# A change to a kernel

A Trainium2 kernel in raw Bass. Each change is traced through the code before it is run; then its result is given, and at the end why.

## The inputs

From the reference program:

~~~python
D_MODEL = 1024
BATCH = 1
SEQ = 1024
DEPTH = 1
HEAD_DIM = 64
N_Q_HEADS = D_MODEL // HEAD_DIM
N_KV_HEADS = N_Q_HEADS // 4
GQA_GROUP = N_Q_HEADS // N_KV_HEADS
ATTN_WIDTH = N_Q_HEADS * HEAD_DIM
KV_WIDTH = N_KV_HEADS * HEAD_DIM
WINDOW = 128
BLOCK = 128
CONV_WIDTH = D_MODEL
CONV_K = 3
D_FF = -(-8 * D_MODEL // (3 * 256)) * 256
SPLIT_SIZES = (ATTN_WIDTH, KV_WIDTH, KV_WIDTH, CONV_WIDTH, CONV_WIDTH, CONV_WIDTH, D_MODEL, D_MODEL)
IN_WIDTH = sum(SPLIT_SIZES)
SPLIT_POINTS = np.cumsum(SPLIT_SIZES)[:-1].tolist()
ALPHA = (2.0 * DEPTH) ** 0.25
BETA = (8.0 * DEPTH) ** -0.25
LN_EPS = 1e-5
NEG_INF = -1e30
kernel_name = "hybrid_shortconv_swa_sink_alibi_deepnorm"
_drawn_inputs = setup_inputs
def setup_inputs(seed: int = 0) -> dict:
    key = jax.random.key(seed)
    ks = jax.random.split(key, 13)
    f32 = jnp.float32
    x = jax.random.normal(ks[0], (BATCH, SEQ, D_MODEL), f32)
    w_in = jax.random.normal(ks[1], (DEPTH, D_MODEL, IN_WIDTH), f32) * D_MODEL ** -0.5
    conv_w = jax.random.normal(ks[2], (DEPTH, CONV_K, CONV_WIDTH), f32) * CONV_K ** -0.5
    attn_sinks = jax.random.normal(ks[3], (DEPTH, N_Q_HEADS), f32) * 0.5
    w_out = jax.random.normal(ks[4], (DEPTH, D_MODEL, D_MODEL), f32) * (D_MODEL ** -0.5 * BETA)
    ln1_g = 1.0 + 0.02 * jax.random.normal(ks[5], (DEPTH, D_MODEL), f32)
    ln1_b = 0.02 * jax.random.normal(ks[6], (DEPTH, D_MODEL), f32)
    w_gate = jax.random.normal(ks[7], (DEPTH, D_MODEL, D_FF), f32) * D_MODEL ** -0.5
    w_up = jax.random.normal(ks[8], (DEPTH, D_MODEL, D_FF), f32) * D_MODEL ** -0.5
    w_down = jax.random.normal(ks[9], (DEPTH, D_FF, D_MODEL), f32) * (D_FF ** -0.5 * BETA)
    ln2_g = 1.0 + 0.02 * jax.random.normal(ks[10], (DEPTH, D_MODEL), f32)
    ln2_b = 0.02 * jax.random.normal(ks[11], (DEPTH, D_MODEL), f32)
    return {"x": x, "w_in": w_in, "conv_w": conv_w, "attn_sinks": attn_sinks, "w_out": w_out,
            "ln1_g": ln1_g, "ln1_b": ln1_b, "w_gate": w_gate, "w_up": w_up, "w_down": w_down,
            "ln2_g": ln2_g, "ln2_b": ln2_b}
def setup_inputs(seed=0):
    import zlib
    import numpy as np
    out = dict(_drawn_inputs(seed))
    spreads = {}
    factors = {'attn_sinks': 7.906, 'ln2_g': 2.923, 'ln2_b': 2.83}
    for name, (base, spread) in spreads.items():
        noise = np.random.default_rng([zlib.crc32(name.encode()), seed]).standard_normal(out[name].shape)
        drawn = base * np.exp(spread * noise) if base else spread * noise
        out[name] = __import__('jax').numpy.asarray(drawn.astype(out[name].dtype))
    for name, factor in factors.items():
        out[name] = (out[name] * factor).astype(out[name].dtype)
    return out
~~~

## The kernel

This version passes the check below. Parts that the changes do not touch are left out, as marked.

~~~python
from contextlib import ExitStack
import numpy as np
import concourse.bass as bass
from concourse import mybir
F32 = mybir.dt.float32
F32R = mybir.dt.float32r
ALU = mybir.AluOpType
ACT = mybir.ActivationFunctionType
AX_X = mybir.AxisListType.X
P = 128
D = 1024
S = 1024
DT = D // P
HALF = 512
HD = 64
NQ, NKV = 16, 4
G = NQ // NKV
NB = S // P
DFF = 2816
FT = DFF // P
NG = FT // 2
ALPHA = 2.0 ** 0.25
EPS = 1e-5
NEG = -1e30
SCALE = HD ** -0.5
COL_Q, COL_K, COL_V = 0, D, D + NKV * HD
COL_CB = COL_V + NKV * HD
COL_CC, COL_CH, COL_GC, COL_GA = (COL_CB + D * n for n in (1, 2, 3, 4))
PRO_TILES = 4
TILES = [("q", 0), ("q", 1), ("ga", 0), ("ga", 1)] + [(x, j) for j in (0, 1) for x in ("cc", "ch", "gc", "cb")]
PRO_UNITS = [(0, 0), (1, 0), (0, 1), (1, 1), (2, 0), (2, 1), (3, 0), (3, 1)]
NT = len(TILES)
IN_TILES = PRO_TILES + NKV * NT
OUT_TILES = 2 * DT
COLS = {"q": COL_Q, "ga": COL_GA, "cc": COL_CC, "ch": COL_CH, "cb": COL_CB, "gc": COL_GC}
# ... lines 36 to 48 left out
STEPS = head_schedule()
WARM = [26, 4, 4, 4, 0]
LAST = [("unit", 0), ("rows", 0), ("unit", 1), ("silu", 0), ("rows", 1), ("unit", 2), ("rows", 2), ("unit", 3),
        ("silu", 1)] + [("rows", i) for i in range(3, NB)]
SOFT = 8
def turned(n, kb):
    return 0 if n == 0 else 2 * n - 1 + kb
NTURN = 2 * NB - 1
def build(nc, x, w_in, conv_w, sinks, w_out, ln1_g, ln1_b, w_gate, w_up, w_down, ln2_g, ln2_b, out):
    ctx = ExitStack()
    with ctx:
        def sem(name):
            return ctx.enter_context(nc.semaphore(name))
        def sb(stack, name, shape, dt=F32):
            return stack.enter_context(nc.sbuf_tensor(name, shape, dt))
        act_hi = sb(ctx, "act_hi", [P, DT, S], F32R)
        act_lo = sb(ctx, "act_lo", [P, DT, S], F32R)
        res = sb(ctx, "res", [P, DT, S])
# ... lines 67 to 76 left out
        inv = sb(ctx, "inv", [P, NB // 2])
# ... lines 78 to 83 left out
        with ExitStack() as st:
# ... lines 85 to 100 left out
            yc = sb(st, "yc", [P, S])
            tgc = sb(st, "tgc", [P, S])
            o_lo = sb(st, "o_lo", [HD, G * P])
            o_sum = sb(st, "o_sum", [P, 2, P])
            mx = sb(st, "mx", [P, G])
# ... lines 106 to 113 left out
        with ExitStack() as st:
            acc = sb(st, "acc", [P, HALF])
            sq_acc = sb(st, "sq_acc", [P, 2, HALF])
            sq = sb(st, "sq", [P, 2, HALF])
# ... lines 118 to 135 left out
        ps = ctx.enter_context(nc.psum_tensor("ps", [P, 8, HALF], F32))
        SCORE, TURN, OUT = 3, 5, 7
# ... lines 138 to 141 left out
        tables = sem("tables")
        x_turned, x_hi_s, x_lo_s = sem("x_turned"), sem("x_hi_done"), sem("x_lo_done")
        w_hi_s, w_lo_s = sem("w_hi_done"), sem("w_lo_done")
        unit_s = sem("unit_done")
        k_copied, v_copied, v_turned, v_kept = sem("k_copied"), sem("v_copied"), sem("v_turned"), sem("v_kept")
        prep_act, prep_dve = sem("head_prep_act"), sem("head_prep_dve")
        q_hi_s, q_lo_s = sem("q_hi_done"), sem("q_lo_done")
# ... lines 149 to 154 left out
        m_hi_s, m_lo_s, xsum_s = sem("m_hi_done"), sem("m_lo_done"), sem("x_sum_done")
        out_s, res_s = sem("out_unit_done"), sem("res_tile_done")
        acc_s, cen_s, sq_s = sem("channel_sum_step"), sem("centred"), sem("squared")
        even_s, odd_s, stat_s = sem("even_squares_step"), sem("odd_squares_step"), sem("stat_done")
# ... lines 159 to 170 left out
        def half(h):
            return slice(h * HALF, (h + 1) * HALF)
        def blk(n):
            return slice(n * P, (n + 1) * P)
        def fp(ap):
            return ap.bitcast(F32)
        def unit_bank(u):
            return u % 3
        def consumed(k, u):
            kind, j = TILES[u // 2]
            h = u % 2
            if kind == "q":
                return q_lo_s, 8 * k + 4 * j + 2 * h + 2
            if kind == "ga":
                return ga_s, 4 * k + 2 * j + h + 1
            if kind == "cc":
                return cc_s, 4 * k + 2 * j + h + 1
            if kind == "gc":
                return gc_s, 4 * k + 2 * j + h + 1
            return conv_s, 24 * k + 12 * j + (4 * h + 1 if kind == "ch" else 11 + h)
        def ffn_raw(s):
            return raw_b[:, s] if s < 2 else raw[:, s - 2] if s < 4 else raw_d[:, s - 4]
        def ffn_hi(s):
            return w_hi_b[:, s] if s < 2 else w_hi[:, s - 2] if s < 4 else wd_hi[:, s - 4]
        def ffn_lo(s):
            return w_lo_b[:, s] if s < 2 else w_lo[:, s - 2] if s < 4 else wd_lo[:, s - 4]
        def out_slot(v):
            return 4 + v % 2 if v in (10, 11, 14, 15) else 2 + v % 2
        def out_slot_free(v):
            return v - 1 if v < 10 else DT if v < 12 else v - 3
        def out_hi(v):
            hi = ffn_hi(out_slot(v))
            return hi if v not in (10, 11, 14, 15) else hi.rearrange("p (t c) -> p t c", c=P)
        def out_lo(v):
            lo = ffn_lo(out_slot(v))
            return lo if v not in (10, 11, 14, 15) else lo.rearrange("p (t c) -> p t c", c=P)
        OB = 4
        MEAN, VAR, INV = 6, 7, 5
        ROW_BANKS = [4, 6, 4, 6, 0, 2, 4, 6]
        def row_out(i):
            return raw_b[:, i % 4].rearrange("p t c -> p (t c)") if i % 4 < 2 else raw_d[:, i % 4 - 2]
        def row_banks(i):
            return ps[:, ROW_BANKS[i]:ROW_BANKS[i] + 2, :]
        @block.sync
        def _(sp):
            def load_w(tile_slot, w, col):
                src = w[0, :, bass.ds(col, P)].rearrange("(t p) c -> p t c", p=P)
                sp.dma_start(raw[:, tile_slot], src).then_inc(w_in_s[tile_slot], 16)
            for i in range(NB):
                sp.dma_start(xs[:, i, :], x[0, blk(i), :]).then_inc(x_in[i], 16)
                if i in (0, 3):
                    load_w(i // 3, w_in, COL_K + P * (i // 3))
            with nc.allow_non_contiguous_dma(reason="per-channel parameters, loaded once"):
                sp.dma_start(snk[:], sinks[0:1, :].partition_broadcast(P)).then_inc(params_in, 16)
                for t in range(3):
                    sp.dma_start(cw[:, :, t], conv_w[0, t].rearrange("(m p) -> p m", p=P)).then_inc(params_in, 16)
                for dst, src in ((lng, ln1_g), (lnb, ln1_b)):
                    sp.dma_start(dst[:], src[0].rearrange("(m p) -> p m", p=P)).then_inc(params_in, 16)
            for t in (2, 3):
                sp.wait_ge(w_lo_s, t - 1)
                load_w(t % 2, w_in, COL_V + P * (t - 2))
            with sp.Fori(0, NKV) as k:
                for i, (kind, j) in enumerate(TILES):
                    sp.wait_ge(w_lo_s, k * NT + (PRO_TILES + i - 1))
                    load_w(i % 2, w_in, k * (2 * P) + (COLS[kind] + P * j))
            def load_ffn(g, s):
                if s < 4:
                    w = (w_gate, w_up)[s % 2]
                    src = w[0, :, bass.ds(g * (2 * P) + P * (s // 2), P)].rearrange("(t p) c -> p t c", p=P)
                else:
                    src = w_down[0, bass.ds(g * (2 * P) + P * (s - 4), P), :]
                sp.dma_start(ffn_raw(s), src).then_inc(fw_in[s], 16)
            for v in range(OUT_TILES):
                sp.wait_ge(w_lo_s, IN_TILES + v - 1)
                load_w(v % 2, w_out, P * (v % DT))
                if v == DT:
                    sp.wait_ge(merge_s, 2 * NKV)
                    load_ffn(0, 0)
                    load_ffn(0, 1)
            for s in (2, 3):
                sp.wait_ge(w_lo_s, IN_TILES + OUT_TILES - 3 + s)
                load_ffn(0, s)
            sp.wait_ge(out_s, OUT_TILES)
# ... lines 254 to 272 left out
        def _(pool):
# ... lines 274 to 291 left out
            def low_part(count, slot):
                pool.wait_ge(w_hi_s, count)
                pool.tensor_tensor(w_lo[:, slot], raw[:, slot], fp(w_hi[:, slot]), ALU.subtract).then_inc(w_lo_s, 1)
            for t in range(6):
                low_part(t + 1, t % 2)
            def merge(k, h):
                pool.wait_ge(conv_s, k * 24 + (23 + h))
                pool.wait_ge(o_s, k * (3 * NB) + (3 * NB // 2) * (h + 1))
                both = res[:, bass.ds(k * 2, 2), half(h)]
                pool.tensor_tensor(both, both, tga[:, :, half(h)], ALU.add).then_inc(merge_s, 1)
            with pool.Fori(0, NKV) as k:
# ... lines 303 to 307 left out
            def ffn_low_part(g, s):
                pool.wait_ge(fw_hi_s, g * 6 + (s + 1))
                pool.tensor_tensor(ffn_lo(s), ffn_raw(s), fp(ffn_hi(s)), ALU.subtract).then_inc(fw_lo_s, 1)
            def channel_sum(q, m):
                if m == 0:
                    return
                pool.wait_ge(res_s, OB + DT * q + m + 1)
                first = res[:, 0, half(q)] if m == 1 else acc[:]
                if m == 1:
                    if q:
                        pool.wait_ge(stat_s, 1)
                else:
                    pool.wait_ge(acc_s, 7 * q + m - 1)
                pool.tensor_tensor(acc[:], first, res[:, m, half(q)], ALU.add).then_inc(acc_s, 1)
            def even_squares(q):
                for m in (2, 4, 6):
                    pool.wait_ge(sq_s, 8 * q + m + 1)
                    if m > 2:
                        pool.wait_ge(even_s, 3 * q + m // 2 - 1)
                    pool.tensor_tensor(sq_acc[:, 0], sq_acc[:, 0], sq[:, 0], ALU.add).then_inc(even_s, 1)
            def out_low_part(v):
                pool.wait_ge(w_hi_s, IN_TILES + v + 1)
                pool.tensor_tensor(out_lo(v), raw[:, v % 2], fp(out_hi(v)), ALU.subtract).then_inc(w_lo_s, 1)
            for v in range(DT):
# ... lines 332 to 364 left out
        def _(act):
            def high_part(landed, slot, free, count):
                act.wait_ge(w_in_s[slot], landed)
                if free is not None:
                    act.wait_ge(free, count)
                act.activation(w_hi[:, slot], raw[:, slot], ACT.Copy).then_inc(w_hi_s, 1)
            def x_high(i):
                act.wait_ge(x_turned, i + 1)
                st, cg = i // 2, i % 2
                act.activation(act_hi[:, 4 * cg:4 * cg + 4, blk(st)],
                               ps[:, 4 + i % 4, :].rearrange("p (c s) -> p c s", c=4), ACT.Copy).then_inc(x_hi_s, 1)
            for i in range(16):
                x_high(i)
                if i == 1:
                    high_part(16, 0, None, 0)
                if i == 7:
                    high_part(16, 1, None, 0)
            for n, (t, h) in enumerate(PRO_UNITS):
                act.wait_ge(unit_s, n + 1)
                bank = ps[:, unit_bank(n + 1), :]
                if t < 2:
                    act.wait_ge(x_lo_s, 16)
                    for e in range(2):
                        for to in range(2):
                            act.activation(res[to * HD:(to + 1) * HD, 2 * (2 * t + e), half(h)],
                                           bank[e * HD:(e + 1) * HD, :], ACT.Copy).then_inc(k_copied, 1)
                else:
                    i = n - 4
                    if i >= 2:
                        act.wait_ge(v_turned, i - 1)
                    act.activation(yc[:, half(i % 2)], bank, ACT.Copy).then_inc(v_copied, 1)
                if (t, h) in ((0, 1), (1, 1), (2, 1)):
                    high_part(16 * ((t + 2) // 2 + 1), t % 2, unit_s, n + 1)
            act.wait_ge(v_kept, 8)
            with act.Fori(0, NKV) as k:
                high_part(k * (16 * NT // 2) + 16 * ((PRO_TILES + 1) // 2 + 1), 1, unit_s,
                          k * (2 * NT) + 2 * PRO_TILES)
                act.activation(ks_hi[:], res[:, bass.ds(k * 2, 1), :].rearrange("p a s -> p (a s)"), ACT.Copy).then_inc(prep_act, 1)
                act.activation(vs[:, :, 0:HD],
                               res[:, bass.ds(k * 2 + 1, 1), 0:NB * HD].rearrange("p a (b d) -> p (a b) d", b=NB),
                               ACT.Copy).then_inc(prep_act, 1)
                for step, n in STEPS:
                    if step == "unit":
                        kind, j = TILES[n // 2]
                        h = n % 2
                        bank = ps[:, unit_bank(n), :]
                        done = k * (2 * NT) + (2 * PRO_TILES + n + 1)
                        if kind in ("q", "ga", "cc", "gc"):
                            act.wait_ge(unit_s, done)
                        if kind == "q":
                            for e in range(2):
                                rows = slice(e * HD, (e + 1) * HD)
                                act.activation(q_st[rows, 2 * j + e, half(h)], bank[rows, :],
                                               ACT.Copy).then_inc(q_hi_s, 1)
                        elif kind == "ga":
                            act.activation(tga[:, j, half(h)], bank, ACT.Tanh, scale=0.5).then_inc(ga_s, 1)
                        elif kind == "cc":
                            if j:
                                act.wait_ge(conv_s, k * 24 + 12)
                            act.activation(ccs[:, half(h)], bank, ACT.Copy).then_inc(cc_s, 1)
                        elif kind == "gc":
                            if j:
                                act.wait_ge(conv_s, k * 24 + 10)
                            act.activation(tgc[:, half(h)], bank, ACT.Tanh, scale=0.5).then_inc(gc_s, 1)
                        if h == 1 and n < 2 * NT - 1:
                            i = n // 2
                            high_part(k * (16 * NT // 2) + 16 * ((PRO_TILES + i + 2) // 2 + 1), i % 2, unit_s, done)
                    elif step == "scores":
                        lo = P if n == 0 else 0
                        act.wait_ge(soft_s, k * (SOFT * NB) + (SOFT * n + 5))
                        act.activation(sink_e[:], sink_d[:], ACT.Exp).then_inc(exp_s, 1)
                        for g in range(G):
                            act.activation(prob[:, g, lo:], prob[:, g, lo:], ACT.Exp, bias=neg_m[:, g:g + 1],
                                           accum_out=rsum[:, g:g + 1]).then_inc(exp_s, 1)
                    elif step == "turn":
                        for kb in range(1 if n == 0 else 0, 2):
                            i = k * NTURN + (turned(n, kb) + 1)
                            act.wait_ge(turn_s, i)
                            act.activation(pt_hi[:, kb], ps[:, TURN + kb, :], ACT.Copy).then_inc(pt_hi_s, 1)
                    else:
                        act.wait_ge(values_s, k * NB + (n + 1))
                        if n:
                            act.wait_ge(o_s, k * (3 * NB) + 3 * n)
                        act.activation(o_lo[:], ps[HD:P, OUT, :], ACT.Copy).then_inc(olo_s, 1)
                act.wait_ge(merge_s, k * 2 + 1)
            for h in range(2):
                act.wait_ge(merge_s, 2 * (NKV - 1) + h + 1)
                for m in range(DT):
                    if (h, m) == (0, 1):
                        high_part(16 * ((IN_TILES + 1) // 2 + 1), 1, unit_s, 2 * IN_TILES)
                    act.activation(m_hi[h][:, m], res[:, m, half(h)], ACT.Copy, scale=0.5).then_inc(m_hi_s, 1)
            def ffn_high_part(g, s, free, count):
                act.wait_ge(fw_in[s], (g + 1) * 16)
                act.wait_ge(free, count)
                act.activation(ffn_hi(s), ffn_raw(s), ACT.Copy).then_inc(fw_hi_s, 1)
            def squares(q, ms=range(DT)):
                for m in ms:
                    act.wait_ge(cen_s, 8 * q + m + 1)
                    if m >= 2 and 3 * q + (m - 2) // 2:
                        act.wait_ge((even_s, odd_s)[m % 2], 3 * q + (m - 2) // 2)
                    dst = sq_acc[:, m] if m < 2 else sq[:, m % 2]
                    act.activation(dst, res[:, m, half(q)], ACT.Square).then_inc(sq_s, 1)
            def root(q):
                act.wait_ge(stat_s, 3 * q + 2)
                act.activation(std[:], ps[:, VAR, 0:4], ACT.Sqrt, bias=eps[:]).then_inc(std_s, 1)
            def norm_high(q, ms):
                for m in ms:
                    act.wait_ge(norm_s, 8 * q + m + 1)
                    act.activation(act_hi[:, m, half(q)], res[:, m, half(q)], ACT.Identity,
                                   bias=lnb[:, m:m + 1]).then_inc(n_hi_s, 1)
            def out_high_part(v):
                act.wait_ge(w_in_s[v % 2], 16 * ((IN_TILES + v) // 2 + 1))
                act.wait_ge(out_s, out_slot_free(v))
                act.activation(out_hi(v), raw[:, v % 2], ACT.Copy).then_inc(w_hi_s, 1)
            act.wait_ge(params_in, 16 * 6)
            for v in range(2, 12):
# ... lines 481 to 494 left out
            def silu(g, h, t):
                act.wait_ge(f_s, g * 8 + (4 * h + 2 * t + 1))
                if h:
                    act.wait_ge(hid_s, g * 12 + (3 * t + 1))
                act.activation(tanh_g[:, t], ps[:, 2 * t, :], ACT.Tanh, scale=0.5).then_inc(silu_s, 1)
                act.wait_ge(hid_s, g * 12 + (6 * h + 3 * t + 2))
                act.activation(hid_hi[:, t, half(h)], hid[:, t], ACT.Copy, scale=0.5).then_inc(silu_s, 1)
            squares(1)
            silu(0, 0, 0)
# ... lines 504 to 518 left out
            def row_centre(i):
                act.wait_ge(bn_s, 4 * i + 3)
                act.activation(std2[:, i % 2:i % 2 + 1], mv[:, i % 2, 1:2], ACT.Sqrt, bias=eps[:]).then_inc(std2_s, 1)
                act.wait_ge(bn_s, 4 * i + 4)
                if i >= 4:
                    act.wait_ge(stored[i % 4], 16 * (i // 4))
                for bs in ((0, 2),) if i < NB - 1 else ((0, 1), (1, 2)):
                    cols = slice(bs[0] * HALF, bs[1] * HALF)
                    act.activation(row_out(i)[:, cols].rearrange("p (b s) -> p b s", s=HALF),
                                   row_banks(i)[:, bs[0]:bs[1]], ACT.Identity,
                                   bias=neg_mean[:, i % 2:i % 2 + 1]).then_inc(rcen_s, 1)
            for step, n in LAST:
                if step == "silu":
                    silu(NG - 1, 1, n)
                elif step == "rows":
                    row_centre(n)
        @block.vector
        def _(dve):
            dve.wait_ge(tables, 13)
            for i in range(16):
                dve.wait_ge(x_hi_s, i + 1)
                st, cg = i // 2, i % 2
                dst = (slice(None), slice(4 * cg, 4 * cg + 4), blk(st))
                dve.tensor_tensor(act_lo[dst], ps[:, 4 + i % 4, :].rearrange("p (c s) -> p c s", c=4),
                                  fp(act_hi[dst]), ALU.subtract).then_inc(x_lo_s, 1)
            for i in range(4):
                j, h = i // 2, i % 2
                dve.wait_ge(v_turned, i + 1)
                src = ps[:, 3 + i % 2, :].rearrange("p (b e d) -> p e b d", b=4, e=2)
                for e in range(2):
                    dst = res[:, 2 * (2 * j + e) + 1, 4 * HD * h:4 * HD * (h + 1)].rearrange("p (b d) -> p b d", b=4)
                    dve.tensor_copy(dst, src[:, e]).then_inc(v_kept, 1)
            dve.wait_ge(params_in, 16 * 6)
            with dve.Fori(0, NKV) as k:
                def prep_done(n):
                    dve.wait_ge(prep_dve, k * 9 + n)
                dve.wait_ge(prep_act, k * 2 + 1)
                dve.tensor_tensor(ks_lo[:], res[:, bass.ds(k * 2, 1), :].rearrange("p a s -> p (a s)"),
                                  fp(ks_hi[:]), ALU.subtract).then_inc(prep_dve, 1)
                dve.wait_ge(prep_act, k * 2 + 2)
                dve.tensor_tensor(vs[:, :, HD:2 * HD],
                                  res[:, bass.ds(k * 2 + 1, 1), 0:NB * HD].rearrange("p a (b d) -> p (a b) d", b=NB),
                                  fp(vs[:, :, 0:HD]), ALU.subtract).then_inc(prep_dve, 1)
                for g in range(G):
                    dve.scalar_tensor_tensor(out=bias[:, g], in0=negdist[:], scalar=slope[:, g:g + 1], in1=mask[:],
# ... lines 564 to 569 left out
                def conv_done(j, n):
                    if 12 * j + n:
                        dve.wait_ge(conv_s, k * 24 + (12 * j + n))
                def unit(n):
                    kind, j = TILES[n // 2]
                    h = n % 2
                    bank = ps[:, unit_bank(n), :]
                    done = k * (2 * NT) + (2 * PRO_TILES + n + 1)
                    cols = half(h)
                    if kind == "q":
                        for e in range(2):
                            rows, other = slice(e * HD, (e + 1) * HD), slice((1 - e) * HD, (2 - e) * HD)
                            dve.wait_ge(q_hi_s, k * 8 + (4 * j + 2 * h + 2))
                            dve.tensor_tensor(q_st[other, 2 * j + e, cols], bank[rows, :],
                                              fp(q_st[rows, 2 * j + e, cols]), ALU.subtract).then_inc(q_lo_s, 1)
                    elif kind == "ch":
                        dve.wait_ge(unit_s, done)
                        dve.wait_ge(cc_s, k * 4 + (2 * j + h + 1))
                        conv_done(j, 4 * h)
                        dve.tensor_tensor(u_pad[:, 2 + h * HALF:2 + (h + 1) * HALF], bank, ccs[:, cols],
                                          ALU.mult).then_inc(conv_s, 1)
                        conv_done(j, 4 * h + 1)
                        dve.tensor_scalar(yc[:, cols], u_pad[:, h * HALF:(h + 1) * HALF], cwc[:, j, 0:1], None,
                                          ALU.mult).then_inc(conv_s, 1)
                        for t in (1, 2):
                            conv_done(j, 4 * h + 1 + t)
                            dve.scalar_tensor_tensor(out=yc[:, cols], in0=u_pad[:, h * HALF + t:(h + 1) * HALF + t],
                                                     scalar=cwc[:, j, t:t + 1], in1=yc[:, cols], op0=ALU.mult,
                                                     op1=ALU.add).then_inc(conv_s, 1)
                    elif kind == "gc":
                        dve.wait_ge(gc_s, k * 4 + (2 * j + h + 1))
                        conv_done(j, 8 + h)
                        dve.scalar_tensor_tensor(out=yc[:, cols], in0=tgc[:, cols], scalar=1.0, in1=yc[:, cols],
                                                 op0=ALU.add, op1=ALU.mult).then_inc(conv_s, 1)
                    elif kind == "cb":
                        dve.wait_ge(unit_s, done)
                        conv_done(j, 10 + h)
                        dve.tensor_tensor(res[:, bass.ds(k * 2 + j, 1), cols].rearrange("p a s -> p (a s)"), bank,
                                          yc[:, cols], ALU.mult).then_inc(conv_s, 1)
                def soft_done(n, step):
                    if SOFT * n + step:
                        dve.wait_ge(soft_s, k * (SOFT * NB) + (SOFT * n + step))
# ... lines 612 to 624 left out
                def normalise(n):
                    lo = P if n == 0 else 0
                    dve.wait_ge(exp_s, k * (5 * NB) + (5 * n + 5))
                    dve.tensor_tensor(rden[:], rsum[:], sink_e[:], ALU.add).then_inc(soft_s, 1)
                    soft_done(n, 6)
                    dve.reciprocal(rden[:], rden[:]).then_inc(soft_s, 1)
                    soft_done(n, 7)
                    dve.tensor_tensor(prob[:, :, lo:], prob[:, :, lo:],
                                      rden[:].rearrange("p (g o) -> p g o", o=1).broadcast_to([P, G, 2 * P - lo]),
                                      ALU.mult).then_inc(soft_s, 1)
                def gate_attention(n):
                    def o_done(i):
                        if 3 * n + i:
                            dve.wait_ge(o_s, k * (3 * NB) + (3 * n + i))
                    dve.wait_ge(olo_s, k * NB + (n + 1))
                    o_done(0)
                    o_ps = ps[0:HD, OUT, :].rearrange("p (j e q) -> p e j q", j=2, e=2)
                    lo = o_lo[:].rearrange("p (j e q) -> p e j q", j=2, e=2)
                    for e in range(2):
                        dve.tensor_tensor(o_sum[e * HD:(e + 1) * HD], o_ps[:, e], lo[:, e], ALU.add).then_inc(o_s, 1)
                    o_done(2)
                    dve.wait_ge(ga_s, k * 4 + 4)
# ... lines 647 to 664 left out
            def mixer_low(h, m):
                dve.wait_ge(m_hi_s, DT * h + m + 1)
                dve.scalar_tensor_tensor(out=m_lo[h][:, m], in0=res[:, m, half(h)], scalar=0.5,
                                         in1=fp(m_hi[h][:, m]), op0=ALU.mult, op1=ALU.subtract).then_inc(m_lo_s, 1)
            def x_sum(h, m):
                dve.wait_ge(m_lo_s, DT * h + m + 1)
                dve.tensor_tensor(res[:, m, half(h)], fp(act_hi[:, m, half(h)]), fp(act_lo[:, m, half(h)]),
                                  ALU.add).then_inc(xsum_s, 1)
            def centre(q):
                def odd_squares(m):
                    dve.wait_ge(sq_s, 8 * q + m + 1)
                    if m > 3:
                        dve.wait_ge(odd_s, 3 * q + m // 2 - 1)
                    dve.tensor_tensor(sq_acc[:, 1], sq_acc[:, 1], sq[:, 1], ALU.add).then_inc(odd_s, 1)
                dve.wait_ge(stat_s, 3 * q + 1)
                for m in range(DT):
                    tile = res[:, m, half(q)]
                    dve.tensor_tensor(tile, tile, ps[:, MEAN, :], ALU.subtract).then_inc(cen_s, 1)
                    if m == 5:
# ... lines 684 to 686 left out
            def invert(q):
                dve.wait_ge(std_s, q + 1)
                dve.reciprocal(inv[:], std[:]).then_inc(inv_s, 1)
            def norm_low(q, m):
                dve.wait_ge(n_hi_s, 8 * q + m + 1)
                dve.scalar_tensor_tensor(out=act_lo[:, m, half(q)], in0=res[:, m, half(q)], scalar=lnb[:, m:m + 1],
                                         in1=fp(act_hi[:, m, half(q)]), op0=ALU.add,
                                         op1=ALU.subtract).then_inc(n_lo_s, 1)
            def normalise_half(q, ms):
                dve.wait_ge(stat_s, 3 * q + 3)
                dve.wait_ge(sq_s, 8 * q + 8)
                for m in ms:
                    tile = res[:, m, half(q)]
                    dve.scalar_tensor_tensor(out=tile, in0=tile, scalar=lng[:, m:m + 1], in1=ps[:, INV, :],
                                             op0=ALU.mult, op1=ALU.mult).then_inc(norm_s, 1)
                    if m > ms[0]:
                        norm_low(q, m - 1)
                norm_low(q, ms[-1])
            def scale_residual(q):
                dve.wait_ge(n_lo_s, 8 * q + 8)
                for m in range(DT):
                    dve.tensor_scalar(res[:, m, half(q)], res[:, m, half(q)], lnb[:, m:m + 1], ALPHA,
                                      ALU.add, ALU.mult).then_inc(scaled_s, 1)
            dve.memset(acc[:], 0.0).then_inc(res_s, OB)
            for m in range(DT):
                mixer_low(0, m)
            for v in range(OUT_TILES):
                h, m = v // DT, v % DT
                if h == 0:
                    x_sum(0, m)
                dve.wait_ge(out_s, v + 1)
                dve.wait_ge(xsum_s, DT * 2 if h else 2 * m + 1)
                dve.scalar_tensor_tensor(out=res[:, m, half(h)], in0=res[:, m, half(h)], scalar=ALPHA,
                                         in1=ps[:, v % OB, :], op0=ALU.mult, op1=ALU.add).then_inc(res_s, 1)
                if h == 0:
                    mixer_low(1, m)
                    x_sum(1, m)
                if v == DT + 1:
                    dve.wait_ge(res_s, OB + DT)
                    centre(0)
                if v == DT + 3:
                    invert(0)
# ... lines 729 to 732 left out
            def hidden(g, h, t):
# ... lines 734 to 742 left out
                dve.scalar_tensor_tensor(out=hid_lo[:, t, half(h)], in0=hid[:, t], scalar=0.5,
                                         in1=fp(hid_hi[:, t, half(h)]), op0=ALU.mult,
                                         op1=ALU.subtract).then_inc(hid_s, 1)
            dve.wait_ge(res_s, OB + OUT_TILES)
            centre(1)
            hidden(0, 0, 0)
# ... lines 749 to 753 left out
            def add_down(g, v):
                h, m = v // DT, v % DT
                dve.wait_ge(d_s, g * 16 + (v + 1))
                dve.tensor_tensor(res[:, m, half(h)], res[:, m, half(h)], ps[:, 4 + v % 4, :],
                                  ALU.add).then_inc(add_s, 1)
            with dve.Fori(0, NG - 1) as g:
# ... lines 760 to 767 left out
            def row_stats(i):
                k = i % 2
                for b in range(2):
                    dve.wait_ge(ot_s, 2 * i + b + 1)
                    dve.bn_stats(bn[:, k, b], row_banks(i)[:, b]).then_inc(bn_s, 1)
                dve.wait_ge(bn_s, 4 * i + 2)
                dve.bn_aggr(mv[:, k], bn[:, k].rearrange("p b s -> p (b s)")).then_inc(bn_s, 1)
                dve.wait_ge(bn_s, 4 * i + 3)
                dve.tensor_scalar(neg_mean[:, k:k + 1], mv[:, k, 0:1], -1.0, None, ALU.mult).then_inc(bn_s, 1)
            def row_scale(i):
                k = i % 2
                dve.wait_ge(std2_s, i + 1)
                dve.reciprocal(inv2[:, k:k + 1], std2[:, k:k + 1]).then_inc(inv2_s, 1)
                dve.wait_ge(inv2_s, i + 1)
                for b in range(1 if i < NB - 1 else 2):
                    cols = slice(0, D) if i < NB - 1 else half(b)
                    dve.wait_ge(rcen_s, i + b + 1)
                    dve.scalar_tensor_tensor(out=row_out(i)[:, cols], in0=row_out(i)[:, cols],
                                             scalar=inv2[:, k:k + 1], in1=ln2_rows[:, 0, cols], op0=ALU.mult,
                                             op1=ALU.mult).then_inc(rgam_s, 1)
# ... lines 788 to 798 left out
        def _(pe):
            def product(bank, w_h, w_l, a_hi, a_lo, tiles, ready=None):
                for t in range(tiles):
                    if ready is not None:
                        ready(t)
                    pe.matmul(bank, w_h(t), a_hi(t), start=(t == 0), stop=False)
                    pe.matmul(bank, w_h(t), a_lo(t), start=False, stop=False)
                    last = pe.matmul(bank, w_l(t), a_hi(t), start=False, stop=(t == tiles - 1))
                return last
            def project(slot, h, bank, ready=None):
                return product(ps[:, bank, :], lambda t: w_hi[:, slot, t], lambda t: w_lo[:, slot, t],
                               lambda t: act_hi[:, t, half(h)], lambda t: act_lo[:, t, half(h)], DT, ready)
            pe.wait_ge(tables, 2)
            def warm_up(n):
                for _ in range(n):
                    pe.transpose(ps[:, 3, 0:P], ident[:], ident[:])
            def turn_x(i):
                st, cg = i // 2, i % 2
                pe.wait_ge(x_in[st], 16)
                if i >= 4:
                    pe.wait_ge(x_lo_s, i - 3)
                for c in range(4):
                    last = pe.transpose(ps[:, 4 + i % 4, blk(c)], xs[:, st, blk(4 * cg + c)], ident[:])
                last.then_inc(x_turned, 1)
            def turn_v(i):
                pe.wait_ge(v_copied, i + 1)
                if i >= 2:
                    pe.wait_ge(v_kept, 2 * (i - 1))
                for b in range(4):
                    last = pe.transpose(ps[:, 3 + i % 2, blk(b)], yc[:, (i % 2) * HALF + b * P:(i % 2) * HALF + (b + 1) * P],
                                        ident[:])
                last.then_inc(v_turned, 1)
            def weave(at, ready=None):
                def hook(t):
                    if ready is not None:
                        ready(t)
                    if t in at:
                        at[t]()
                return hook
            warm_up(WARM[0])
            for i in range(8):
                turn_x(i)
                if i % 2:
                    warm_up(WARM[1 + i // 2])
            turns = [{4: lambda: turn_x(8), 5: lambda: turn_x(9), 7: lambda: turn_x(10)},
                     {0: lambda: turn_x(11), 2: lambda: turn_x(12), 3: lambda: turn_x(13),
                      5: lambda: turn_x(14), 6: lambda: turn_x(15)}]
            for n, (t, h) in enumerate(PRO_UNITS):
                pe.wait_ge(w_lo_s, t + 1)
                if n >= 3:
                    if n - 3 < 4:
                        pe.wait_ge(k_copied, 4 * (n - 2))
                    else:
                        pe.wait_ge(v_copied, n - 6)
                hook = weave(turns[n] if n < 2 else {},
                             (lambda c: pe.wait_ge(x_lo_s, 7 + c // 4)) if n == 0 else None)
                if n > 0:
                    pe.wait_ge(x_lo_s, 16 if h else 8)
                project(t % 2, h, unit_bank(n + 1), hook).then_inc(unit_s, 1)
                if n >= 5:
                    turn_v(n - 5)
            turn_v(3)
            pe.wait_ge(v_kept, 8)
            with pe.Fori(0, NKV) as k:
                for step, n in STEPS:
                    if step == "unit":
                        if n % 2 == 0:
                            pe.wait_ge(w_lo_s, k * NT + (PRO_TILES + n // 2 + 1))
                        if n == 2:
                            pe.wait_ge(prep_dve, k * 9 + 1)
                        if n >= 3:
                            pe.wait_ge(*consumed(k, n - 3))
                        project((n // 2) % 2, n % 2, unit_bank(n)).then_inc(unit_s, 1)
                    elif step == "scores":
                        if n == 0:
                            pe.wait_ge(prep_dve, k * 9 + 2)
                            pe.wait_ge(q_lo_s, k * 8 + 8)
                        else:
                            pe.wait_ge(soft_s, k * (SOFT * NB) + (SOFT * (n - 1) + 1))
                        keys = slice(max(n - 1, 0) * P, (n + 1) * P)
                        for g in range(G):
                            dst = scores_ps[:, g, (P if n == 0 else 0):]
                            pe.matmul(dst, q_st[:, g, blk(n)], ks_hi[:, keys], start=True, stop=False)
                            last = pe.matmul(dst, q_st[:, g, blk(n)], ks_lo[:, keys], start=False, stop=True)
                        last.then_inc(scores_s, 1)
                    elif step == "turn":
                        pe.wait_ge(soft_s, k * (SOFT * NB) + (SOFT * n + SOFT))
# ... lines 886 to 904 left out
                pe.wait_ge(o_s, k * (3 * NB) + (3 * NB - 1))
            def mean(q):
                pe.wait_ge(acc_s, 7 * (q + 1))
                pe.matmul(ps[:, MEAN, :], mean_of[:], acc[:], start=True, stop=True).then_inc(stat_s, 1)
            def variance(q):
                pe.wait_ge(even_s, 3 * (q + 1))
                pe.wait_ge(odd_s, 3 * (q + 1))
                for b in range(4):
                    for part in range(2):
                        last = pe.matmul(ps[:, VAR, b:b + 1], sq_acc[:, part, blk(b)], mean_of[:, 0:1],
                                         start=(part == 0), stop=(part == 1))
                last.then_inc(stat_s, 1)
            def spread(q):
                pe.wait_ge(inv_s, q + 1)
                for b in range(4):
                    last = pe.matmul(ps[:, INV, blk(b)], inv[:, b:b + 1].broadcast_to([P, P]), ident[:],
                                     start=True, stop=True)
                last.then_inc(stat_s, 1)
            def project_out(h, v, w, bank, at={}):
                pe.wait_ge(w_lo_s, v + (IN_TILES + 1))
                pe.wait_ge(res_s, v + 1)
                return product(ps[:, bank, :], lambda t: out_hi(w)[:, t], lambda t: out_lo(w)[:, t],
                               lambda t: m_hi[h][:, t], lambda t: m_lo[h][:, t], DT,
                               weave(at, lambda t: pe.wait_ge(m_lo_s, DT * h + t + 1))).then_inc(out_s, 1)
            with pe.Fori(0, DT // OB) as i:
                for e in range(OB):
                    project_out(0, i * OB + e, e, e)
            for v in range(DT, 2 * DT):
                project_out(1, v, v, v % OB, {DT + 1: {0: lambda: mean(0)}, DT + 3: {7: lambda: variance(0)},
                                              DT + 4: {4: lambda: spread(0)}}.get(v, {}))
            def gate_up(g, h, s, ready=None):
                if h == 0:
                    pe.wait_ge(fw_lo_s, g * 6 + (s + 1))
                w_h, w_l = ffn_hi(s), ffn_lo(s)
                product(ps[:, s, :], lambda t: w_h[:, t], lambda t: w_l[:, t],
                        lambda t: act_hi[:, t, half(h)], lambda t: act_lo[:, t, half(h)], DT,
                        ready).then_inc(f_s, 1)
            def down(g, h, m):
                v = h * DT + m
                if m == 0:
                    pe.wait_ge(fw_lo_s, g * 6 + 6)
                    pe.wait_ge(hid_s, g * 12 + 6 * (h + 1))
                if v >= 4:
                    pe.wait_ge(add_s, g * 16 + (v - 3))
                product(ps[:, 4 + v % 4, :], lambda t: wd_hi[:, t, blk(m)], lambda t: wd_lo[:, t, blk(m)],
                        lambda t: hid_hi[:, t, half(h)], lambda t: hid_lo[:, t, half(h)], 2).then_inc(d_s, 1)
            head_hooks = {0: {4: lambda: mean(1)}, 2: {1: lambda: variance(1), 5: lambda: spread(1)}}
            for s in range(4):
                pe.wait_ge(res_s, OUT_TILES + s + 1)
                gate_up(0, 0, s, weave(head_hooks.get(s, {}),
                                       (lambda t: pe.wait_ge(n_lo_s, t + 1)) if s == 0 else None))
            def second_half(g, s):
                pe.wait_ge(hid_s, g * 12 + (3 * (s // 2) + 1 + s % 2))
                gate_up(g, 1, s, (lambda t: pe.wait_ge(n_lo_s, DT + t + 1)) if s == 0 else None)
            with pe.Fori(0, NG - 1) as g:
                for s in range(4):
                    second_half(g, s)
                for h in range(2):
                    for m in range(DT):
                        down(g, h, m)
                for s in range(4):
                    pe.wait_ge(hid_s, g * 12 + (6 + 3 * (s // 2) + 1 + s % 2))
                    gate_up(g + 1, 0, s)
                pe.wait_ge(add_s, g * 16 + 2 * DT)
            def last_rows(i):
# ... lines 970 to 975 left out
                for b in range(2):
                    bank = row_banks(i)[:, b]
                    for c in range(4):
                        pe.matmul(bank[:, blk(c)], res[:, 4 * b + c, blk(i)], ident[:], is_transpose=True,
                                  start=(c == 0), stop=False)
                    for t in range(2):
                        pe.matmul(bank, hid_hi[:, t, blk(i)], wd_hi[:, t, half(b)], start=False, stop=False)
                        pe.matmul(bank, hid_hi[:, t, blk(i)], wd_lo[:, t, half(b)], start=False, stop=False)
                        last = pe.matmul(bank, hid_lo[:, t, blk(i)], wd_hi[:, t, half(b)], start=False, stop=(t == 1))
                    last.then_inc(ot_s, 1)
            for step, n in LAST:
# ... lines 987 to 990 left out
_INS = ["x", "w_in", "conv_w", "attn_sinks", "w_out", "ln1_g", "ln1_b", "w_gate", "w_up", "w_down", "ln2_g", "ln2_b"]
def kernel(**inputs):
# ... lines 993 to 996 left out
    for name in _INS:
        a = np.ascontiguousarray(inputs[name])
        arrays[f"in_{name}"] = a
        args.append(nc.dram_tensor(f"in_{name}", a.shape, mybir.dt.from_np(a.dtype), kind="ExternalInput").ap())
    out = nc.dram_tensor("out", (1, S, D), F32, kind="ExternalOutput").ap()
# ... lines 1002 to 1005 left out
~~~

## The check

Each version is built for the chip and then run in the instruction-level simulator with its race detector on. The run must end, and the outputs must be finite and agree with the reference within bounds. A version can fail by a data race, a semaphore race, a deadlock, NaN or inf, wrong values, a read of memory that it has not written, or a refusal by the build. The simulator fills memory that was never written with NaN and refuses most reads of bytes that still belong to an earlier tile.

## Change 1, to the kernel above

~~~diff
--- before.py
+++ after.py
@@ -219,7 +219,7 @@
             for i in range(NB):
                 sp.dma_start(xs[:, i, :], x[0, blk(i), :]).then_inc(x_in[i], 16)
                 if i in (0, 3):
-                    load_w(i // 3, w_in, COL_K + P * (i // 3))
+                    load_w(i // 3, w_in, COL_V + P * (i // 3))
             with nc.allow_non_contiguous_dma(reason="per-channel parameters, loaded once"):
                 sp.dma_start(snk[:], sinks[0:1, :].partition_broadcast(P)).then_inc(params_in, 16)
                 for t in range(3):
@@ -228,7 +228,7 @@
                     sp.dma_start(dst[:], src[0].rearrange("(m p) -> p m", p=P)).then_inc(params_in, 16)
             for t in (2, 3):
                 sp.wait_ge(w_lo_s, t - 1)
-                load_w(t % 2, w_in, COL_V + P * (t - 2))
+                load_w(t % 2, w_in, COL_K + P * (t - 2))
             with sp.Fori(0, NKV) as k:
                 for i, (kind, j) in enumerate(TILES):
                     sp.wait_ge(w_lo_s, k * NT + (PRO_TILES + i - 1))
@@ -383,19 +383,19 @@
                 act.wait_ge(unit_s, n + 1)
                 bank = ps[:, unit_bank(n + 1), :]
                 if t < 2:
-                    act.wait_ge(x_lo_s, 16)
+                    if n >= 2:
+                        act.wait_ge(v_turned, n - 1)
+                    act.activation(yc[:, half(n % 2)], bank, ACT.Copy).then_inc(v_copied, 1)
+                else:
+                    j = t - 2
                     for e in range(2):
                         for to in range(2):
-                            act.activation(res[to * HD:(to + 1) * HD, 2 * (2 * t + e), half(h)],
+                            act.activation(res[to * HD:(to + 1) * HD, 2 * (2 * j + e), half(h)],
                                            bank[e * HD:(e + 1) * HD, :], ACT.Copy).then_inc(k_copied, 1)
-                else:
-                    i = n - 4
-                    if i >= 2:
-                        act.wait_ge(v_turned, i - 1)
-                    act.activation(yc[:, half(i % 2)], bank, ACT.Copy).then_inc(v_copied, 1)
                 if (t, h) in ((0, 1), (1, 1), (2, 1)):
                     high_part(16 * ((t + 2) // 2 + 1), t % 2, unit_s, n + 1)
             act.wait_ge(v_kept, 8)
+            act.wait_ge(k_copied, 16)
             with act.Fori(0, NKV) as k:
                 high_part(k * (16 * NT // 2) + 16 * ((PRO_TILES + 1) // 2 + 1), 1, unit_s,
                           k * (2 * NT) + 2 * PRO_TILES)
@@ -448,10 +448,10 @@
                         act.activation(o_lo[:], ps[HD:P, OUT, :], ACT.Copy).then_inc(olo_s, 1)
                 act.wait_ge(merge_s, k * 2 + 1)
             for h in range(2):
+                if h == 1:
+                    high_part(16 * ((IN_TILES + 1) // 2 + 1), 1, unit_s, 2 * IN_TILES)
                 act.wait_ge(merge_s, 2 * (NKV - 1) + h + 1)
                 for m in range(DT):
-                    if (h, m) == (0, 1):
-                        high_part(16 * ((IN_TILES + 1) // 2 + 1), 1, unit_s, 2 * IN_TILES)
                     act.activation(m_hi[h][:, m], res[:, m, half(h)], ACT.Copy, scale=0.5).then_inc(m_hi_s, 1)
             def ffn_high_part(g, s, free, count):
                 act.wait_ge(fw_in[s], (g + 1) * 16)
@@ -542,7 +542,7 @@
                 dve.tensor_tensor(act_lo[dst], ps[:, 4 + i % 4, :].rearrange("p (c s) -> p c s", c=4),
                                   fp(act_hi[dst]), ALU.subtract).then_inc(x_lo_s, 1)
             for i in range(4):
-                j, h = i // 2, i % 2
+                j, h = PRO_UNITS[i]
                 dve.wait_ge(v_turned, i + 1)
                 src = ps[:, 3 + i % 2, :].rearrange("p (b e d) -> p e b d", b=4, e=2)
                 for e in range(2):
@@ -707,7 +707,7 @@
                 for m in range(DT):
                     dve.tensor_scalar(res[:, m, half(q)], res[:, m, half(q)], lnb[:, m:m + 1], ALPHA,
                                       ALU.add, ALU.mult).then_inc(scaled_s, 1)
-            dve.memset(acc[:], 0.0).then_inc(res_s, OB)
+            dve.memset(inv[:], 0.0).then_inc(res_s, OB)
             for m in range(DT):
                 mixer_low(0, m)
             for v in range(OUT_TILES):
@@ -847,23 +847,24 @@
                 pe.wait_ge(w_lo_s, t + 1)
                 if n >= 3:
                     if n - 3 < 4:
-                        pe.wait_ge(k_copied, 4 * (n - 2))
+                        pe.wait_ge(v_copied, n - 2)
                     else:
-                        pe.wait_ge(v_copied, n - 6)
+                        pe.wait_ge(k_copied, 4 * (n - 6))
                 hook = weave(turns[n] if n < 2 else {},
                              (lambda c: pe.wait_ge(x_lo_s, 7 + c // 4)) if n == 0 else None)
                 if n > 0:
                     pe.wait_ge(x_lo_s, 16 if h else 8)
                 project(t % 2, h, unit_bank(n + 1), hook).then_inc(unit_s, 1)
-                if n >= 5:
-                    turn_v(n - 5)
-            turn_v(3)
-            pe.wait_ge(v_kept, 8)
+                if 1 <= n < 5:
+                    turn_v(n - 1)
+            pe.wait_ge(k_copied, 8)
             with pe.Fori(0, NKV) as k:
                 for step, n in STEPS:
                     if step == "unit":
                         if n % 2 == 0:
                             pe.wait_ge(w_lo_s, k * NT + (PRO_TILES + n // 2 + 1))
+                        if n in (1, 2):
+                            pe.wait_ge(k_copied, 8 + 4 * n)
                         if n == 2:
                             pe.wait_ge(prep_dve, k * 9 + 1)
                         if n >= 3:
@@ -948,7 +949,7 @@
                     pe.wait_ge(add_s, g * 16 + (v - 3))
                 product(ps[:, 4 + v % 4, :], lambda t: wd_hi[:, t, blk(m)], lambda t: wd_lo[:, t, blk(m)],
                         lambda t: hid_hi[:, t, half(h)], lambda t: hid_lo[:, t, half(h)], 2).then_inc(d_s, 1)
-            head_hooks = {0: {4: lambda: mean(1)}, 2: {1: lambda: variance(1), 5: lambda: spread(1)}}
+            head_hooks = {0: {5: lambda: mean(1)}, 2: {1: lambda: variance(1), 6: lambda: spread(1)}}
             for s in range(4):
                 pe.wait_ge(res_s, OUT_TILES + s + 1)
                 gate_up(0, 0, s, weave(head_hooks.get(s, {}),
~~~

### Trace

1. The hunks, in diff order.
 - SP: weight tiles 0 and 1 now load from `COL_V`, tiles 2 and 3 from `COL_K`; `raw` slots and `w_in_s` are unchanged.
 - ACT prologue: units with t<2 go to `yc` (`v_copied`), units with t>=2 go to `res` (`k_copied`). The `x_lo_s` 16 wait goes; a `k_copied` 16 wait comes before the loop.
 - ACT merge stage: the high part of tile 53 (`w_hi` slot 1) moves from after `m_hi[0][:,0]` to before the h=1 merge wait.
 - DVE: V copies take `j, h = PRO_UNITS[i]`.
 - DVE: the memset carrying `res_s` += 4 targets `inv`, not `acc`.
 - PE prologue: bank-free waits are swapped and `turn_v` moves to n=1..4. `v_kept` 8 becomes `k_copied` 8, with waits of 12 and 16 at loop units 1 and 2.
 - PE: `mean(1)` moves to t=5, `spread(1)` to t=6.

2. Do columns and destinations agree? `load_w(i // 3, w_in, COL_V + P * (i // 3))` gives V channels 0..127 in tile 0 and 128..255 in tile 1. Tiles 2 and 3 get `COL_K + 0` and `COL_K + 128`. The K copy has j=t-2, so t=2 writes `res` planes 0 and 2, and t=3 writes 4 and 6. V units in order are (0,0),(1,0),(0,1),(1,1), and DVE takes these pairs: i=1 gives j=1,h=0, planes 5 and 7, columns 0..255; i=2 gives j=0,h=1, planes 1 and 3, columns 256..511. The loop reads plane 2k for K and 2k+1, columns 0..511, for V. The mapping is right.

3. Are the two `yc` halves reused safely? ACT n=0 writes half 0, n=1 half 1. n=2 waits `v_turned` 1, n=3 waits 2. `turn_v(i)` reads half i%2 after `v_copied` i+1. Each overwrite follows its transpose. The later DVE write of `yc` in the ch unit follows DVE's wait for `v_turned` 4.

4. PSUM in the prologue. Unit banks are (n+1)%3: 1,2,0,1,2,0,1,2.
 - n=3 reuses bank 1 after `v_copied` 1, n=4 bank 2 after 2, n=5 bank 0 after 3, n=6 bank 1 after 4.
 - n=7 reuses bank 2, held by unit 4, after `k_copied` 4*(7-6)=4, which is all four copies of unit 4.
 - Loop unit 0 uses bank 0, last held by prologue unit 5: 8 copies, closed by `k_copied` 8. Loop unit 1 uses bank 1, held by unit 6: `8 + 4 * n` = 12. Loop unit 2 uses bank 2, held by unit 7: 16. For k>0 these waits are already met.

5. Can an earlier `turn_v` meet the x transposes? `turn_v(0)`, after n=1, uses bank 3; only warm-up transposes from the same engine used it. `turn_v(1)`, after n=2, uses bank 4, last held by `turn_x(12)`. Unit n=2 is (0,1), so PE has waited `x_lo_s` 16: both ACT and DVE have read it. `turn_v(2)` and `turn_v(3)` wait `v_kept` 2 and 4, so banks 3 and 4 are drained.

6. Scores use banks 3 and 4, and PE no longer waits `v_kept` 8 itself. Scores n=0 waits `prep_dve` k*9+2. That increment follows `prep_act` 2, which ACT gives after `act.wait_ge(v_kept, 8)`. The last V reads are ordered before the first scores matmul by that chain.

7. Does dropping ACT's `x_lo_s` 16 expose `xs` or `res`? The placement of `xs` is left out. ACT has nevertheless passed `x_high(15)`, which waits `x_turned` 16, so every PE read of `xs` is over. DVE's first V write to `res` follows its 16 `x_hi_s` waits, which carry the same fact. ACT's first K write follows unit 4, issued after PE waited `x_lo_s` 16. The new self-wait `k_copied` 16 orders ACT's copies before `ks_hi` reads `res`; DVE's read follows `prep_act`.

8. Is there a cycle in the prologue?
 - PE n=1 holds `turn_x(11..15)` before `turn_v(0)` waits `v_copied` 1, so ACT can finish x and copy unit 0.
 - `turn_v(1)` needs unit 1's copy, `turn_v(2)` needs unit 2's copy, which needs only `unit_s` 3 and `v_turned` 1. `turn_v(3)` needs unit 3's copy: `unit_s` 4 and `v_turned` 2.
 - Unit 4 needs `w_lo_s` 3, from the high part ACT issues at n=2 after `unit_s` 3. Unit 6 needs 4, from ACT n=3. SP's loads wait only `w_lo_s` 1 and 2.
 - Loop unit 2 waits `prep_dve` 1, fed by ACT after `k_copied` 16; all eight prologue units precede it. No cycle.

9. The moved high part: 16*((52+1)//2+1)=432, slot 1, `unit_s` 104. The seven `m_hi[0]` copies now before it wait only for `merge_s` 7, already met. It precedes the wait for `merge_s` 8, so a Pool low part of tile 53 placed before the second merge is still fed. Pool's loop body is partly left out, but ACT already waited `merge_s` 7 ahead of this tile in the old order. `out_high_part` starts at v=2, so the count order of `w_hi_s` is kept. No wait here can close on itself.

10. Was `acc` read as zeros? `channel_sum` at m=1 takes `res[:, 0, half(q)]` as its first operand and writes all of `acc`; `mean` waits `acc_s` 7. The zeros were never used. `inv` is [128,4] F32, legal for a Vector memset. Its next write, `reciprocal(inv, std)`, comes after DVE waits `res_s` 12, which includes the memset. PE reads `inv` only after `inv_s`. The count of 4 is intact.

11. Does `mean(1)` at t=5 risk deadlock? It now sits behind `n_lo_s` 6 instead of 5, while `centre(1)` waits `stat_s` 4. Lines 729-732 are left out, so could `norm_low(0, 5)` come after `centre(1)`? DVE prints `centre(1)` then `hidden(0,0,0)`. ACT's matching `silu(0, 0, 0)` waits `f_s` 1, which needs the whole first unit and so `n_lo_s` 8. Nothing printed lies between the two DVE calls, so all eight low parts precede `centre(1)`, apart from the unseen lines inside `centre`. On ACT, `squares(1)` is directly followed by `silu(0, 0, 0)`, so the `norm_high(0, ...)` calls also precede it. The suspicion closes.

12. `spread(1)` one tile later in s=2 adds no wait besides its `inv_s` 2, because s=2 has no `ready`. It still precedes that unit's end, and `MEAN` 6 and `INV` 5 stay apart from gate banks 0..3. `variance(1)` stays put.

13. No semaphore gains a second incrementing engine: `k_copied` and `v_copied` remain ACT's, `res_s` DVE's. ScalarE and VectorE queues are strict FIFO and matmuls complete in program order, as the Trainium skill's PSUM page states; reuse here rests on explicit counts as well. No tile grows.

14. No fault is found. The riskiest new access is the first scores write to banks 3 and 4 without PE's own `v_kept` wait, closed by `pe.wait_ge(prep_dve, k * 9 + 2)` through ACT's `v_kept` 8. The next is `mean(1)` behind `n_lo_s` 6, closed by step 11. The forecast is a pass, with small doubt left on unseen lines.

Verdict before the run: it passes the check (chance of passing: 90 in 100).

### Result

The version passed the check.

## Why change 1 passed

A near version failed with a data race:

~~~text
RaceCondition: Single-core race (core 0)
READ(res) without proper synchronization with prior op WRITE(res) which is Activation instruction #29, but this READ is only synchronized with Activation instructions through #28.
Prior Instruction I-619 : ACT Activation wait:S[unit_done]>=6 out=[dt.float32@res_set+512:[[8192, 64], [1, 512]]] in=[dt.float32@ps_set:[[4096, 64], [1, 512]], 0, 1, 0] func=ActivationFunctionType.Copy  update:S[k_copied]++1
Current Instruction I-661 : ACT Activation out=[dt.float32r@ks_hi_set:[[1024, 128], [1, 1024]]] in=[dt.float32@res_set:R[Activation_tmp_659][[8192, 128], [1, 1024]], 0, 1, 0] func=ActivationFunctionType.Copy  update:S[head_prep_act]++1
~~~

From that version to this one:

~~~diff
--- before.py
+++ after.py
@@ -396,4 +396,5 @@
                     high_part(16 * ((t + 2) // 2 + 1), t % 2, unit_s, n + 1)
             act.wait_ge(v_kept, 8)
+            act.wait_ge(k_copied, 16)
             with act.Fori(0, NKV) as k:
                 high_part(k * (16 * NT // 2) + 16 * ((PRO_TILES + 1) // 2 + 1), 1, unit_s,
@@ -448,8 +449,8 @@
                 act.wait_ge(merge_s, k * 2 + 1)
             for h in range(2):
+                if h == 1:
+                    high_part(16 * ((IN_TILES + 1) // 2 + 1), 1, unit_s, 2 * IN_TILES)
                 act.wait_ge(merge_s, 2 * (NKV - 1) + h + 1)
                 for m in range(DT):
-                    if (h, m) == (0, 1):
-                        high_part(16 * ((IN_TILES + 1) // 2 + 1), 1, unit_s, 2 * IN_TILES)
                     act.activation(m_hi[h][:, m], res[:, m, half(h)], ACT.Copy, scale=0.5).then_inc(m_hi_s, 1)
             def ffn_high_part(g, s, free, count):
@@ -707,5 +708,5 @@
                     dve.tensor_scalar(res[:, m, half(q)], res[:, m, half(q)], lnb[:, m:m + 1], ALPHA,
                                       ALU.add, ALU.mult).then_inc(scaled_s, 1)
-            dve.memset(acc[:], 0.0).then_inc(res_s, OB)
+            dve.memset(inv[:], 0.0).then_inc(res_s, OB)
             for m in range(DT):
                 mixer_low(0, m)
@@ -949,5 +950,5 @@
                 product(ps[:, 4 + v % 4, :], lambda t: wd_hi[:, t, blk(m)], lambda t: wd_lo[:, t, blk(m)],
                         lambda t: hid_hi[:, t, half(h)], lambda t: hid_lo[:, t, half(h)], 2).then_inc(d_s, 1)
-            head_hooks = {0: {4: lambda: mean(1)}, 2: {1: lambda: variance(1), 5: lambda: spread(1)}}
+            head_hooks = {0: {5: lambda: mean(1)}, 2: {1: lambda: variance(1), 6: lambda: spread(1)}}
             for s in range(4):
                 pe.wait_ge(res_s, OUT_TILES + s + 1)
~~~

The place most easily broken is ACT reading back its own K copies. `act.activation(ks_hi[:], res[:, bass.ds(k * 2, 1), :]...` reads `res` plane 0 in the first trip. In the kernel before the change K came first: PE waited `k_copied` up to 16 before prologue unit 6, and ACT then waited for that unit's `unit_s` 7, so it had a completion proof for all 16 copies.

With K last, PE's waits ahead of the prologue units reach only `pe.wait_ge(k_copied, 4 * (n - 6))` = 4, at n=7; its `k_copied` 8 comes after the last of them. ACT inherits that through `unit_s` 8, and `act.wait_ge(v_kept, 8)` covers V alone. The added `act.wait_ge(k_copied, 16)` covers the other twelve.

The near version lacks it. Its message names I-619, a Copy with `wait:S[unit_done]>=6` into `res` at offset 512 on 64 partitions. That is the first copy of unit n=5, (2,1), thus K copy five, the first beyond the inherited 4. The reader I-661 fills `ks_hi` and is synchronized only through #28, one short of #29.

The rule: issue order on one engine does not order a read after its own engine's write; a wait or an explicit drain must. Of the differing lines, only this wait orders that pair.

On a chip. No chip run of this version is shown, and a pass in the simulator leaves that open.

The trace in hindsight. The forecast was right. Step 7 decided it: "The new self-wait `k_copied` 16 orders ACT's copies before `ks_hi` reads `res`" names the line whose absence failed in the near version. Step 14 ranked the scores write to banks 3 and 4 as riskiest; the near run's pair is the one step 7 closed. Steps 7, 9 and 11 lean on left-out lines: the placement of `xs`, Pool's loop body, and the calls of `norm_low` and `norm_high`. The pass settles, for the simulator, the deadlock doubts about the moved high part and about `mean(1)` behind `n_lo_s` 6.

To carry over. When a change reorders producers in a prologue, recount which completions each engine inherits through another engine's waits, including an engine's reads of its own writes, and check that an explicit wait covers the rest.
